# A change to a kernel

A Trainium2 kernel in Tile. Each change is traced through the code before it is run; then its result is given, and at the end why.

## The inputs

From the reference program:

~~~python
D_MODEL = 1024
BATCH = 1
SEQ = 512
DEPTH = 2
CHUNK = 64
EPS = 1e-6
NEG_INF = -1e30
N_BRANCH = 3
BR_WIDTH = 512
SGU_BLOCK = 128
SGU_GROUPS = 8
SGU_GROUP_DIM = BR_WIDTH // SGU_GROUPS
MLA_HEADS = 8
MLA_NOPE = 64
MLA_ROPE = 32
MLA_V = 64
MLA_QK = MLA_NOPE + MLA_ROPE
MLA_Q_RANK = 256
MLA_KV_RANK = 128
ROPE_BASE = 10000.0
Q_BLOCK = 128
CA_HEADS = 8
CA_HEAD_DIM = BR_WIDTH // CA_HEADS
LEFT_CHUNKS = 8
BAND = (LEFT_CHUNKS + 1) * CHUNK
REL_CLIP = 128
IN_WIDTHS = (BR_WIDTH, BR_WIDTH, BR_WIDTH,
             MLA_Q_RANK, MLA_KV_RANK, MLA_ROPE, BR_WIDTH,
             BR_WIDTH, BR_WIDTH, BR_WIDTH, BR_WIDTH,
             N_BRANCH * D_MODEL)
D_IN = sum(IN_WIDTHS)
kernel_name = "hybrid_sgu_mla_chunkattn_streaming"
_drawn_inputs = setup_inputs
def setup_inputs(seed: int = 0) -> dict:
    key = jax.random.key(seed)
    ks = jax.random.split(key, 16)
    f32 = jnp.float32
    L, D = DEPTH, D_MODEL
    nrm = lambda k, shape, s: jax.random.normal(k, shape, f32) * s
    return {
        "x": jax.random.normal(ks[0], (BATCH, SEQ, D), f32),
        "w_in": nrm(ks[1], (L, D, D_IN), D ** -0.5),
        "pre_g": 1.0 + nrm(ks[2], (L, D), 0.1),
        "post_g": 1.0 + nrm(ks[3], (L, D), 0.1),
        "sgu_ln_g": 1.0 + nrm(ks[4], (L, BR_WIDTH), 0.1),
        "sgu_ln_b": nrm(ks[5], (L, BR_WIDTH), 0.02),
        "sgu_w": nrm(ks[6], (L, SGU_GROUPS, SGU_BLOCK, SGU_BLOCK), SGU_BLOCK ** -0.5),
        "sgu_b": 1.0 + nrm(ks[7], (L, SGU_GROUPS, SGU_BLOCK), 0.1),
        "mla_q_norm_g": 1.0 + nrm(ks[8], (L, MLA_Q_RANK), 0.1),
        "mla_kv_norm_g": 1.0 + nrm(ks[9], (L, MLA_KV_RANK), 0.1),
        "mla_w_uq": nrm(ks[10], (L, MLA_Q_RANK, MLA_HEADS * MLA_QK), MLA_Q_RANK ** -0.5),
        "mla_w_ukv": nrm(ks[11], (L, MLA_KV_RANK, MLA_HEADS * (MLA_NOPE + MLA_V)), MLA_KV_RANK ** -0.5),
        "ca_rel_bias": nrm(ks[12], (L, CA_HEADS, 2 * REL_CLIP + 1), 0.5),
        "w_branch": nrm(ks[13], (L, N_BRANCH, BR_WIDTH, D), BR_WIDTH ** -0.5),
        "gate_b": nrm(ks[14], (L, N_BRANCH, D), 0.1),
        "w_out": nrm(ks[15], (L, D, D), D ** -0.5),
    }
def setup_inputs(seed=0):
    import zlib
    import numpy as np
    out = dict(_drawn_inputs(seed))
    spreads = {}
    factors = {'sgu_ln_b': 4.672, 'mla_q_norm_g': 4.733, 'mla_kv_norm_g': 2.946}
    for name, (base, spread) in spreads.items():
        noise = np.random.default_rng([zlib.crc32(name.encode()), seed]).standard_normal(out[name].shape)
        drawn = base * np.exp(spread * noise) if base else spread * noise
        out[name] = __import__('jax').numpy.asarray(drawn.astype(out[name].dtype))
    for name, factor in factors.items():
        out[name] = (out[name] * factor).astype(out[name].dtype)
    return out
~~~

## The kernel

This version passes the check below.

~~~python
from contextlib import ExitStack
import concourse.bass as bass
import concourse.tile as tile
from concourse import bass_utils, mybir
from concourse.masks import make_identity
from concourse._compat import with_exitstack
F32 = mybir.dt.float32
F32R = mybir.dt.float32r
AF = mybir.ActivationFunctionType
ALU = mybir.AluOpType
AX = mybir.AxisListType
PSUM = bass.MemoryType.PSUM
P = 128
L = 2
D = 1024
S = 512
KT = D // P
TB = S // P
BW = 512
BT = BW // P
H = 8
QK = 96
NOPE = 64
ROPE = 32
HALF = ROPE // 2
EPS = 1e-6
NEG = -1e30
PTS = 384
LAG = 3
RATES = ((8, 3.55), (18, 3.24), (26, 3.3), (32, 3.85), (35, 4.48), (40, 4.84), (99, 3.55))
def f32(ap):
    return ap.bitcast(F32)
@with_exitstack
def trunk_kernel(ctx, tc, x, wtm, wqd, wrv, wqk, wfm, wgate, wbr, wout,
                 cols, post_g, ln_g, ln_b, sgu_wt, rel, csnd, out):
    nc = tc.nc
    v_, s_, g_, t_ = nc.vector, nc.scalar, nc.gpsimd, nc.tensor
    cst = ctx.enter_context(tc.tile_pool(name="cst", bufs=1))
    wp = ctx.enter_context(tc.tile_pool(name="wp", bufs=4))
    wk = ctx.enter_context(tc.tile_pool(name="wk", bufs=1))
    sm = ctx.enter_context(tc.tile_pool(name="sm", bufs=4))
    cs = ctx.enter_context(tc.tile_pool(name="cs", bufs=1))
    psm = ctx.enter_context(tc.tile_pool(name="psm", bufs=3, space=PSUM))
    pss = ctx.enter_context(tc.tile_pool(name="pss", bufs=2, space=PSUM))
    pst = ctx.enter_context(tc.tile_pool(name="pst", bufs=2, space=PSUM))
    pso = ctx.enter_context(tc.tile_pool(name="pso", bufs=1, space=PSUM))
    dr = ctx.enter_context(tc.tile_pool(name="dr", bufs=1, space=bass.MemoryType.DRAM))
    A_h = cst.tile([P, KT, S], F32R, name="A_h")
    A_l = cst.tile([P, KT, S], F32R, name="A_l")
    mrg = cst.tile([P, KT, S], F32, name="mrg")
    YT = cst.tile([P, TB, BW], F32, name="YT")
    X = cst.tile([P, 2 * BT, S], F32R, name="X")
    QR = mrg[:, 5:7, :].rearrange("p a (c d) -> p (a c) d", d=256)
    krp = YT[:, :, 384:384 + ROPE]
    csn = YT[:, :, 416:448]
    cos, sin = csn[:, :, 0:HALF], csn[:, :, HALF:ROPE]
    vt = cst.tile([P, TB, 2 * BW], F32R, name="vt")
    PT_h = cst.tile([P, TB * PTS + P], F32R, name="PT_h")
    PT_l = cst.tile([P, TB * PTS + P], F32R, name="PT_l")
    x1 = dr.tile([S, D], F32, name="x1")
    ident = cs.tile([P, P], F32, name="ident")
    make_identity(nc, ident)
    mhalf = cs.tile([P, 1], F32, name="mhalf")
    g_.memset(mhalf, -0.5)
    ZB = 3 * PTS + 2 * P
    g_.memset(PT_h[:, ZB:ZB + P].bitcast(F32), 0.0)
    g_.memset(PT_l[:, ZB:ZB + P].bitcast(F32), 0.0)
    cnt = [0]
    def split_w(src_ap, cols, pool=True):
        return split_raw(load_raw(src_ap, cols), cols, pool)
    def load_raw(src_ap, cols):
        raw = wp.tile([P, 1024], F32, name="wraw", tag="wraw", bufs=3)
        nc.sync.dma_start(out=raw[:, :cols], in_=src_ap)
        return raw
    def after(ins, first):
        tc.add_manual_dep(ins.ins, first.ins.name,
                          mybir.DependencyInfo(mybir.DependencyClass.NoSync, mybir.DependencyReason.DATA),
                          reason="order in the queue")
    def split_raw(raw, cols, pool, first=None):
        hi = wp.tile([P, 1024], F32R, name="whi", tag="whi", bufs=4)
        lo = wp.tile([P, 1024], F32R, name="wlo", tag="wlo", bufs=4)
        s_.copy(out=hi[:, :cols], in_=raw[:, :cols])
        e = v_
        if pool:
            cnt[0] += 1
            e = g_ if cnt[0] % 2 == 0 else v_
        i = e.tensor_tensor(out=lo[:, :cols], in0=raw[:, :cols], in1=f32(hi[:, :cols]), op=ALU.subtract)
        if first is not None:
            after(i, first)
        return hi, lo
    def mm3(ps, lh, ll, rh, rl, start, stop):
        t_.matmul(out=ps, lhsT=lh, rhs=rh, start=start, stop=False)
        t_.matmul(out=ps, lhsT=lh, rhs=rl, start=False, stop=False)
        t_.matmul(out=ps, lhsT=ll, rhs=rh, start=False, stop=stop)
    def main():
        return psm.tile([P, S], F32, name="pm", tag="pm")
    def tpsum():
        return pst.tile([P, S], F32, name="pt", tag="pt")
    def small(tag, n, bufs=4):
        return sm.tile([P, n], F32, name=tag, tag=tag, bufs=bufs)
    def rstd_of(ssum, n):
        r = small("rs", 2)
        g_.tensor_scalar(out=r[:, 1:2], in0=ssum, scalar1=1.0 / n, scalar2=EPS, op0=ALU.mult, op1=ALU.add)
        g_.tensor_tensor(out=r[:, 0:1], in0=r[:, 1:2], in1=mhalf[:, 0:1], op=ALU.pow)
        return r
    def rstd_rows(ss):
        r = small("rs", 2)
        v_.scalar_tensor_tensor(out=r[:, 1:2], in0=ss[:, 0:1], scalar=EPS, in1=ss[:, 1:2], op0=ALU.add, op1=ALU.add)
        g_.tensor_tensor(out=r[:, 0:1], in0=r[:, 1:2], in1=mhalf[:, 0:1], op=ALU.pow)
        return r
    def x_rows(tb):
        return mrg[:, 2 * tb:2 * tb + 2, :]
    def qtile(nm):
        return wk.tile([P, S], F32R, name=nm, tag="qk", bufs=12)
    def bk_t(n):
        return wk.tile([P, n], F32, name="bk", tag="bk", bufs=2)
    def tmp_t():
        return wk.tile([P, S], F32, name="tmp", tag="tmp", bufs=3)
    def p_t(qb):
        return wk.tile([P, (qb + 1) * P], F32, name=f"pp{qb}", tag=f"pp{qb}", bufs=1)
    def norm_x(tb, c):
        xr = x_rows(tb)
        ss = small("ss", 2)
        j = tmp_t()
        for hf in range(2):
            s_.activation(out=j, in_=xr[:, hf, :], func=AF.Square, scale=D ** -0.5, accum_out=ss[:, hf:hf + 1])
        r = rstd_rows(ss)
        for hf in range(2):
            xs = tmp_t()
            i = v_.tensor_scalar(out=xs, in0=xr[:, hf, :], scalar1=r[:, 0:1], scalar2=None, op0=ALU.mult)
            pt = tpsum()
            for k in range(4):
                t_.transpose(pt[:, k * P:(k + 1) * P], xs[:, k * P:(k + 1) * P], ident)
            for k in range(4):
                d = hf * 4 + k
                sl = (slice(None), d, slice(tb * P, (tb + 1) * P))
                pg = c["pre"][:, d:d + 1]
                s_.activation(out=A_h[sl], in_=pt[:, k * P:(k + 1) * P], func=AF.Copy, scale=pg)
                v_.scalar_tensor_tensor(out=A_l[sl], in0=pt[:, k * P:(k + 1) * P], scalar=pg,
                                        in1=f32(A_h[sl]), op0=ALU.mult, op1=ALU.subtract)
        return i
    def load_consts(l):
        t = cs.tile([P, 4 * KT + H + 3], F32, name=f"col_{l}")
        nc.sync.dma_start(out=t, in_=cols[l])
        c = {"pre": t[:, 0:KT], "gb": t[:, KT:4 * KT], "sb": t[:, 4 * KT:4 * KT + H], "mg": t[:, 4 * KT + H:]}
        c["gbh"] = cs.tile([P, 3 * KT], F32, name=f"gbh_{l}")
        g_.tensor_scalar(out=c["gbh"], in0=c["gb"], scalar1=0.5, scalar2=None, op0=ALU.mult)
        return c
    def tm_unit(pieces, n, tb, c0=0, c1=None):
        c1 = n if c1 is None else c1
        ps = main()
        tbs = slice(tb * P, (tb + 1) * P)
        for j, (hi, lo) in enumerate(pieces):
            for kk in range(2):
                kt = 2 * j + kk
                cs = slice(kk * n + c0, kk * n + c1)
                mm3(ps[:, :c1 - c0], A_h[:, kt, tbs], A_l[:, kt, tbs], hi[:, cs], lo[:, cs], kt == 0, kt == KT - 1)
        return ps
    def fm_unit(src, done):
        hi, lo = split_w(src, 1024)
        ps = main()
        for kt in range(KT):
            mm3(ps, hi[:, kt * P:(kt + 1) * P], lo[:, kt * P:(kt + 1) * P],
                A_h[:, kt, :], A_l[:, kt, :], kt == 0, kt == KT - 1)
            if kt == KT // 2 - 1:
                yield 2.56
        done(ps)
        yield 2.56
    def split_ps(hi, lo, ps, scale=None):
        if scale is None:
            s_.copy(out=hi, in_=ps)
            v_.tensor_tensor(out=lo, in0=ps, in1=f32(hi), op=ALU.subtract)
        else:
            s_.activation(out=hi, in_=ps, func=AF.Copy, scale=scale)
            v_.scalar_tensor_tensor(out=lo, in0=ps, scalar=scale, in1=f32(hi), op0=ALU.mult, op1=ALU.subtract)
    def silu2(ps, long):
        th = tmp_t()
        s_.activation(out=th, in_=ps, func=AF.Tanh, scale=0.5)
        zs = wk.tile([P, S], F32, name="zs", tag="zs", bufs=2) if long else th
        v_.scalar_tensor_tensor(out=zs, in0=th, scalar=1.0, in1=ps, op0=ALU.add, op1=ALU.mult)
        return zs
    def yb_pair():
        return (wk.tile([P, S], F32R, name="ybh", tag="ybh", bufs=4),
                wk.tile([P, S], F32R, name="ybl", tag="ybl", bufs=4))
    def x_pair(k):
        return X[:, k, :], X[:, BT + k, :]
    def gate_units(l, c, i, ys, last):
        for m in range(KT):
            ths = []
            def tanh(ps):
                th = tmp_t()
                s_.activation(out=th, in_=ps, func=AF.Tanh, scale=0.5,
                              bias=c["gbh"][:, i * KT + m:i * KT + m + 1])
                ths.append(th)
            yield from fm_unit(wgate[l, i * KT + m], tanh)
            th = ths[0]
            bh, bl = split_w(wbr[l, i, m], BW)
            pb = main()
            for kt in range(BT):
                mm3(pb, bh[:, kt * P:(kt + 1) * P], bl[:, kt * P:(kt + 1) * P],
                    ys[kt][0], ys[kt][1], kt == 0, kt == BT - 1)
            if i == 0:
                v_.scalar_tensor_tensor(out=mrg[:, m, :], in0=th, scalar=1.0, in1=pb, op0=ALU.add, op1=ALU.mult)
            else:
                v_.scalar_tensor_tensor(out=th, in0=th, scalar=1.0, in1=pb, op0=ALU.add, op1=ALU.mult)
                e = v_ if last else g_
                e.tensor_tensor(out=mrg[:, m, :], in0=mrg[:, m, :], in1=th, op=ALU.add)
            yield 2.56
    def sgu_v(l):
        lng = wk.tile([P, S], F32, name="lng", tag="zs", bufs=2)
        lnb = wk.tile([P, S], F32, name="lnb", tag="zs", bufs=2)
        nc.sync.dma_start(out=lng, in_=ln_g[l:l + 1, :].broadcast_to([P, BW]))
        nc.sync.dma_start(out=lnb, in_=ln_b[l:l + 1, :].broadcast_to([P, BW]))
        pv = [split_w(wtm[l, 0, j], 1024, False) for j in range(4)]
        for tb in range(TB):
            ps = tm_unit(pv, BW, tb)
            st = small("bn", 10, 2)
            mv, r = st[:, 6:8], st[:, 9:10]
            v_.bn_stats(out=st[:, 0:6], in_=ps)
            v_.bn_aggr(out=mv, in_=st[:, 0:6])
            g_.tensor_scalar(out=st[:, 8:9], in0=mv[:, 1:2], scalar1=EPS, scalar2=None, op0=ALU.add)
            g_.tensor_tensor(out=r, in0=st[:, 8:9], in1=mhalf[:, 0:1], op=ALU.pow)
            vn = tmp_t()
            v_.scalar_tensor_tensor(out=vn, in0=ps, scalar=mv[:, 0:1], in1=lng, op0=ALU.subtract, op1=ALU.mult)
            v_.scalar_tensor_tensor(out=vn, in0=vn, scalar=r, in1=lnb, op0=ALU.mult, op1=ALU.add)
            hi, lo = x_pair(tb)
            s_.copy(out=hi, in_=vn)
            v_.tensor_tensor(out=lo, in0=vn, in1=f32(hi), op=ALU.subtract)
            yield 5.1
    def sgu_w(l):
        raw = wp.tile([P, 1024], F32, name="wraw", tag="wraw", bufs=3)
        nc.sync.dma_start(out=raw, in_=sgu_wt[l])
        g_.affine_select(out=raw.rearrange("p (g t) -> p g t", g=H), in_=raw.rearrange("p (g t) -> p g t", g=H),
                         pattern=[[0, H], [1, P]], compare_op=ALU.is_ge, fill=0.0, base=0, channel_multiplier=-1)
        wh, wl = PT_h[:, 0:1024], PT_l[:, 0:1024]
        s_.copy(out=wh, in_=raw)
        v_.tensor_tensor(out=wl, in0=raw, in1=f32(wh), op=ALU.subtract)
    def sgu_mix(l, c):
        wh, wl = PT_h[:, 0:1024], PT_l[:, 0:1024]
        for g in range(H):
            gs = slice(g * P, (g + 1) * P)
            cs = slice(g * 64, (g + 1) * 64)
            ps = pss.tile([P, S], F32, name="ps_s", tag="ps_s")
            po = ps[:, 0:TB * 64].rearrange("p (b c) -> p b c", b=TB)
            mm3(po, wh[:, gs], wl[:, gs], X[:, 0:BT, cs], X[:, BT:2 * BT, cs], True, True)
            s_.activation(out=mrg[:, 0:TB, cs], in_=po, func=AF.Identity, bias=c["sb"][:, g:g + 1])
            if g % 4 == 3:
                yield 1.3
    def sgu_u(l):
        pu = [split_w(wtm[l, 1, j], 1024, False) for j in range(4)]
        for tb in range(TB):
            ps = tm_unit(pu, BW, tb)
            v_.tensor_tensor(out=mrg[:, tb, :], in0=ps, in1=mrg[:, tb, :], op=ALU.mult)
            yield 5.1
    def sgu_zy(l, ys):
        pz = [split_w(wtm[l, 2, j], 1024, False) for j in range(4)]
        def turn(tb):
            pt = tpsum()
            for k in range(BT):
                t_.transpose(pt[:, k * P:(k + 1) * P], mrg[:, tb, k * P:(k + 1) * P], ident)
            tbs = slice(tb * P, (tb + 1) * P)
            split_ps(X[:, 0:BT, tbs], X[:, BT:2 * BT, tbs], pt.rearrange("p (k t) -> p k t", k=BT))
        for tb in range(TB):
            ps = tm_unit(pz, BW, tb)
            if tb > 0:
                turn(tb - 1)
            zs = silu2(ps, False)
            v_.tensor_tensor(out=mrg[:, tb, :], in0=mrg[:, tb, :], in1=zs, op=ALU.mult)
            yield 5.4
        ys += [x_pair(k) for k in range(BT)]
        turn(TB - 1)
        yield 0.4
    def ca_qk(l, kind, p, qk):
        a, b = qtile("qa"), qtile("qb")
        kl = (qtile("kl"), qtile("kl")) if kind else None
        qk[(kind, p)] = (a, b, kl)
        lo, hi = slice(0, 64), slice(64, 128)
        def done(ps):
            if kind == 0:
                for t, r, o in ((a, lo, hi), (b, hi, lo)):
                    s_.activation(out=t[r], in_=ps[r], func=AF.Copy, scale=0.125)
                    v_.scalar_tensor_tensor(out=t[o], in0=ps[r], scalar=0.125, in1=f32(t[r]),
                                            op0=ALU.mult, op1=ALU.subtract)
            else:
                for t, u, r, o in ((a, kl[0], lo, hi), (b, kl[1], hi, lo)):
                    s_.copy(out=t[r], in_=ps[r])
                    v_.tensor_tensor(out=u[r], in0=ps[r], in1=f32(t[r]), op=ALU.subtract)
                    s_.copy(out=t[o], in_=ps[r])
                    g_.tensor_copy(out=u[o], in_=u[r])
        yield from fm_unit(wfm[l, kind * 4 + p], done)
    def z_unit(l, kind, p, zd):
        def done(ps):
            zd[p] = silu2(ps, True)
        yield from fm_unit(wfm[l, kind * 4 + p], done)
    def norm_p(pp, n, se, rc):
        v_.reciprocal(out=rc, in_=se)
        v_.tensor_scalar(out=pp[:, :n], in0=pp[:, :n], scalar1=rc, scalar2=None, op0=ALU.mult)
    def turn_p(pp, qb):
        n = (qb + 1) * P
        pt = tpsum()
        for kb in range(qb + 1):
            t_.transpose(pt[:, kb * P:(kb + 1) * P], pp[:, kb * P:(kb + 1) * P], ident)
        src = pt[:, :n].rearrange("p (k q) -> p k q", k=qb + 1)
        def dst(T):
            b = T[:, qb * P:(qb + 1) * P]
            return bass.AP(b.tensor, b.offset, [list(b.ap[0]), [PTS, qb + 1], [1, P]])
        s_.copy(out=dst(PT_h), in_=src)
        v_.tensor_tensor(out=dst(PT_l), in0=src, in1=f32(dst(PT_h)), op=ALU.subtract)
    def av(h):
        po = pso.tile([P, S], F32, name="po", tag="po")
        for kb in range(TB):
            q0 = min(kb, 2) * P
            n = S - q0
            o = kb * PTS + q0
            lv = vt[:, kb, h * P:(h + 1) * P]
            t_.matmul(out=po[:, q0:], lhsT=lv, rhs=PT_h[:, o:o + n], start=kb == 0, stop=False)
            t_.matmul(out=po[:, q0:], lhsT=lv, rhs=PT_l[:, o:o + n], start=False, stop=kb == TB - 1)
        return po
    def add_halves(po, yo, j):
        tt = tmp_t()
        s_.copy(out=tt[0:64], in_=po[64:128])
        v_.tensor_tensor(out=yo[64 * j:64 * j + 64], in0=po[0:64], in1=tt[0:64], op=ALU.add)
    def finish_y(yo, zs, y, e):
        e.tensor_tensor(out=yo, in0=yo, in1=zs, op=ALU.mult)
        s_.copy(out=y[0], in_=yo)
        v_.tensor_tensor(out=y[1], in0=yo, in1=f32(y[0]), op=ALU.subtract)
        return y
    def split_v(tb, hs, ps_v, nh):
        dv = vt[:, tb, hs * P:(hs + nh) * P].rearrange("p (h s c) -> p h s c", s=2, c=64)
        s_.copy(out=dv[:, :, 0, :], in_=ps_v)
        v_.tensor_tensor(out=dv[:, :, 1, :], in0=ps_v, in1=f32(dv[:, :, 0, :]), op=ALU.subtract)
    def ca_v(l):
        pc = [split_w(wtm[l, 3, j], 1024, False) for j in range(4)]
        for tb in range(TB):
            ps = tm_unit(pc, BW, tb)
            split_v(tb, 0, ps.rearrange("p (h c) -> p h c", c=64), H)
            yield 5.1
    def ca_bias(l, h):
        bias = bk_t(S)
        nc.sync.dma_start(out=bias, in_=rel[l, h])
        g_.memset(bias[0:64, S - 64:S], NEG)
        return bias
    def ca_p(h, qb, q, k, bias):
        j = h % 2
        qs = slice(qb * P, (qb + 1) * P)
        n = (qb + 1) * P
        nn = max(n, 256)
        ps = pss.tile([P, S], F32, name="ps_s", tag="ps_s")
        t_.matmul(out=ps[:, :nn], lhsT=q[j][:, qs], rhs=k[j][:, :nn], start=True, stop=False)
        t_.matmul(out=ps[:, :nn], lhsT=q[j][:, qs], rhs=k[2][j][:, :nn], start=False, stop=True)
        pp = p_t(qb)
        st = small("st", 4)
        mx, nm, se = st[:, 0:1], st[:, 1:2], st[:, 2:3]
        v_.tensor_tensor_reduce(out=pp[:, :n], in0=ps[:, :n], in1=bias[:, S - n:S], scale=1.0, scalar=-3e38,
                                op0=ALU.add, op1=ALU.max, accum_out=mx)
        v_.tensor_scalar(out=nm, in0=mx, scalar1=-1.0, scalar2=None, op0=ALU.mult)
        s_.activation(out=pp[:, :n], in_=pp[:, :n], func=AF.Exp, bias=nm, accum_out=se)
        norm_p(pp, n, st[:, 2:3], st[:, 3:4])
        return pp
    def mla_p(h, qb, t, r, krs):
        a, b, kl = t
        qs = slice(qb * P, (qb + 1) * P)
        n = (qb + 1) * P
        nn = max(n, 256)
        ps = pss.tile([P, S], F32, name="ps_s", tag="ps_s")
        t_.matmul(out=ps[:, :nn], lhsT=a[:, qs], rhs=b[:, :nn], start=True, stop=False)
        t_.matmul(out=ps[:, :nn], lhsT=a[:, qs], rhs=kl[:, :nn], start=False, stop=False)
        t_.matmul(out=ps[:, :nn], lhsT=r[:, qs], rhs=krs[:, :nn], start=False, stop=True)
        v_.memset(ps[0:64, n - 64:n], NEG)
        st = small("st", 4)
        nm, se = st[:, 1:2], st[:, 2:3]
        v_.tensor_reduce(out=nm, in_=ps[:, :n], axis=AX.X, op=ALU.max, negate=True)
        pp = p_t(qb)
        s_.activation(out=pp[:, :n], in_=ps[:, :n], func=AF.Exp, bias=nm, accum_out=se)
        norm_p(pp, n, st[:, 2:3], st[:, 3:4])
        return pp
    def rope(e, x1_, x2_, cs, sn, view):
        ts = [tmp_t(), tmp_t()]
        tv = [view(ts[i // 2][:, (i % 2) * 256:(i % 2) * 256 + 256]) for i in range(4)]
        e.tensor_tensor(out=tv[0], in0=x1_, in1=cs, op=ALU.mult)
        e.tensor_tensor(out=tv[1], in0=x2_, in1=sn, op=ALU.mult)
        e.tensor_tensor(out=tv[2], in0=x1_, in1=sn, op=ALU.mult)
        e.tensor_tensor(out=tv[3], in0=x2_, in1=cs, op=ALU.mult)
        e.tensor_tensor(out=x1_, in0=tv[0], in1=tv[1], op=ALU.subtract)
        e.tensor_tensor(out=x2_, in0=tv[2], in1=tv[3], op=ALU.add)
    def mla_down(l, st, raws, first=None):
        pc = [split_raw(raws[j], 832, False, first) if j < len(raws) else split_w(wqd[l, j], 832, False) for j in range(4)]
        for tb in range(TB):
            ps = tm_unit(pc, 416, tb)
            ss = small("ss", 2)
            j = tmp_t()
            s_.activation(out=j[:, 0:256], in_=ps[:, 0:256], func=AF.Square, accum_out=ss[:, 0:1])
            s_.activation(out=j[:, 256:384], in_=ps[:, 256:384], func=AF.Square, accum_out=ss[:, 1:2])
            s_.copy(out=krp[:, tb, :], in_=ps[:, 384:416])
            rq = rstd_of(ss[:, 0:1], 256)
            rk = rstd_of(ss[:, 1:2], 128)
            v_.tensor_scalar(out=YT[:, tb, 0:256], in0=ps[:, 0:256], scalar1=rq[:, 0:1], scalar2=None, op0=ALU.mult)
            v_.tensor_scalar(out=YT[:, tb, 256:384], in0=ps[:, 256:384], scalar1=rk[:, 0:1], scalar2=None,
                             op0=ALU.mult)
            yield 4.2
        rope(g_, krp[:, :, 0:HALF], krp[:, :, HALF:ROPE], cos, sin,
             lambda t: t[:, 0:64].rearrange("p (a b) -> p a b", b=HALF))
    def mla_c(c, st):
        ct = []
        for k in range(3):
            pt = tpsum()
            for tb in range(TB):
                t_.transpose(pt[:, tb * P:(tb + 1) * P], YT[:, tb, k * P:(k + 1) * P], ident)
            y = yb_pair()
            mg = c["mg"][:, k:k + 1]
            s_.activation(out=y[0], in_=pt, func=AF.Copy, scale=mg)
            v_.scalar_tensor_tensor(out=y[1], in0=pt, scalar=mg, in1=f32(y[0]), op0=ALU.mult, op1=ALU.subtract)
            ct.append(y)
            yield 0.3
        st["ct"] = ct
    def mla_rope(l, st):
        ct = st["ct"]
        wh, wl = split_w(wrv[l], 1024, False)
        for tb in range(TB):
            tbs = slice(tb * P, (tb + 1) * P)
            ps = main()
            for kt in range(2):
                ks = slice(kt * 256, (kt + 1) * 256)
                mm3(ps[:, 0:256], ct[kt][0][:, tbs], ct[kt][1][:, tbs], wh[:, ks], wl[:, ks], kt == 0, kt == 1)
            s_.copy(out=QR[:, tb, :], in_=ps[:, 0:256])
            if tb % 2 == 1:
                yield 1.3
        qv = QR.rearrange("p t (h c) -> p t h c", c=ROPE)
        sh = [P, TB, 4, HALF]
        for hh in range(2):
            q4 = qv[:, :, hh * 4:hh * 4 + 4, :]
            rope(v_, q4[:, :, :, 0:HALF], q4[:, :, :, HALF:ROPE],
                 cos.unsqueeze(2).broadcast_to(sh), sin.unsqueeze(2).broadcast_to(sh),
                 lambda t: t.rearrange("p (a h b) -> p a h b", h=4, b=HALF))
        for tb in range(TB):
            ps = main()
            mm3(ps, ct[2][0][:, tb * P:(tb + 1) * P], ct[2][1][:, tb * P:(tb + 1) * P],
                wh[:, 512:1024], wl[:, 512:1024], True, True)
            split_v(tb, 0, ps.rearrange("p (h c) -> p h c", c=64), H)
            yield 0.64
        krs = wk.tile([P, S], F32R, name="krs", tag="bk", bufs=2)
        pt = tpsum()
        for tb in range(TB):
            t_.transpose(pt[0:ROPE, tb * P:(tb + 1) * P], krp[:, tb, :], ident)
        s_.copy(out=krs[0:32], in_=pt[0:32])
        v_.tensor_tensor(out=krs[64:96], in0=pt[0:32], in1=f32(krs[0:32]), op=ALU.subtract)
        s_.copy(out=krs[32:64], in_=pt[0:32])
        g_.tensor_copy(out=krs[96:128], in_=krs[64:96])
        st["krs"] = krs
        for hh in range(2):
            pt = tpsum()
            for tb in range(TB):
                t_.transpose(pt[:, tb * P:(tb + 1) * P], QR[:, tb, hh * P:(hh + 1) * P], ident)
            split_ps(YT[:, 2 * hh, :].bitcast(F32R), YT[:, 2 * hh + 1, :], pt, QK ** -0.5)
            yield 0.5
    def rope_stack(h, d):
        r = qtile("qr")
        hh, j = divmod(h, 4)
        rs = slice(j * 32, j * 32 + 32)
        v_.tensor_copy(out=r[0:32], in_=YT[rs, 2 * hh, :])
        s_.copy(out=r[32:64], in_=YT[rs, 2 * hh + 1, :])
        g_.tensor_copy(out=r[64:128], in_=r[0:64])
        d[h] = r
    def mla_heads(p, q, k, scale, d, rd):
        lo, hi = slice(0, 64), slice(64, 128)
        for h, r, o in ((0, lo, hi), (1, hi, lo)):
            a, b = qtile("qa"), qtile("ka")
            split_ps(a[r], a[o], q[r], scale)
            s_.copy(out=b[r], in_=k[r])
            s_.copy(out=b[o], in_=k[r])
            if h == 0:
                rope_stack(2 * p, rd)
            kl = qtile("kl")
            v_.tensor_tensor(out=kl[r], in0=k[r], in1=f32(b[r]), op=ALU.subtract)
            g_.tensor_copy(out=kl[o], in_=kl[r])
            d[2 * p + h] = (a, b, kl)
    def mla_pair(l, p, st, d, rd):
        ct = st["ct"]
        wh, wl = split_w(wqk[l, p], 384, False)
        ps = main()
        for kt in range(2):
            ks = slice(kt * P, (kt + 1) * P)
            mm3(ps, wh[:, ks], wl[:, ks], ct[kt][0], ct[kt][1], kt == 0, kt == 1)
        pk = main()
        mm3(pk, wh[:, 256:384], wl[:, 256:384], ct[2][0], ct[2][1], True, True)
        if p < 3:
            mla_heads(p, ps, pk, QK ** -0.5, d, rd)
        else:
            s_.activation(out=mrg[:, 5, :], in_=ps, func=AF.Copy, scale=QK ** -0.5)
            s_.copy(out=mrg[:, 6, :], in_=pk)
            del st["ct"]
        yield 1.92
    def run(gen):
        r = None
        for r in gen:
            pass
        return r
    def step(gen):
        return next(gen, None)
    raws = []
    for tb in range(TB):
        for hf in range(2):
            nc.sync.dma_start(out=x_rows(tb)[:, hf, :], in_=x[tb * P:(tb + 1) * P, hf * 512:(hf + 1) * 512])
        if tb == 0:
            cl = [load_consts(0)]
            raws += [load_raw(wqd[0, j], 832) for j in range(2)]
        if tb == 1:
            raws.append(load_raw(wqd[0, 2], 832))
    first = norm_x(0, cl[0])
    norm_x(1, cl[0])
    dgen = None
    for l in range(L):
        c = cl[l]
        qk, zc, zb, st = {}, {}, {}, {}
        ya, yc, yb = [], [], []
        if l == 0:
            dgen = mla_down(l, st, raws, first)
            del raws
            step(dgen)
            norm_x(2, c)
            norm_x(3, c)
            cl.append(load_consts(1))
        else:
            st = st1
        nc.sync.dma_start(out=csn, in_=csnd)
        run(dgen)
        sgu_w(l)
        vgen = sgu_v(l)
        step(vgen)
        run(mla_c(c, st))
        run(vgen)
        run(z_unit(l, 3, 0, zb))
        bq, br = {}, {}
        rgen = mla_rope(l, st)
        step(rgen)
        step(rgen)
        step(rgen)
        run(z_unit(l, 3, 1, zb))
        run(rgen)
        xgen = sgu_mix(l, c)
        step(xgen)
        run(mla_pair(l, 0, st, bq, br))
        run(xgen)
        ugen = sgu_u(l)
        step(ugen)
        step(ugen)
        rope_stack(1, br)
        ga = gate_units(l, c, 0, ya, False)
        gb = gate_units(l, c, 1, yb, False)
        gc = gate_units(l, c, 2, yc, True)
        def part(g, n, k=3):
            for _ in range(k * n):
                yield next(g)
        units = [(0, ugen), (3, mla_pair(l, 1, st, bq, br)), (0, sgu_zy(l, ya)),
                 (11, mla_pair(l, 2, st, bq, br)), (11, mla_pair(l, 3, st, bq, br)), (11, z_unit(l, 3, 2, zb)), (0, part(ga, 3)), (19, z_unit(l, 3, 3, zb)),
                 (0, part(ga, 2)), (26, part(ga, 1)), (27, ca_qk(l, 0, 0, qk)), (27, ca_qk(l, 1, 0, qk)),
                 (26, part(ga, 1)),
                 (31, ca_qk(l, 0, 1, qk)), (31, ca_qk(l, 1, 1, qk)), (35, ca_v(l)), (35, part(ga, 1)),
                 (35, z_unit(l, 2, 0, zc)), (39, ca_qk(l, 0, 2, qk)), (39, ca_qk(l, 1, 2, qk)), (35, part(gb, 2)),
                 (35, z_unit(l, 2, 1, zc)), (47, ca_qk(l, 0, 3, qk)), (47, ca_qk(l, 1, 3, qk)), (35, part(gb, 2)),
                 (43, z_unit(l, 2, 2, zc)), (35, part(gb, 2)), (51, z_unit(l, 2, 3, zc)), (35, part(gb, 2)),
                 (60, part(gc, 2, 1))]
        credit = 0.0
        pps, bias, yo = {}, {}, None
        NS = 16 * TB
        for i in range(NS + LAG + 1):
            h, qb = divmod(i, TB)
            if h < H:
                pps[i] = mla_p(h, qb, bq[h], br[h], st["krs"])
                if qb == TB - 1:
                    del bq[h], br[h]
            elif h < 2 * H:
                p = (h - H) // 2
                pps[i] = ca_p(h - H, qb, qk[(0, p)], qk[(1, p)], bias[h - H])
                if qb == TB - 1:
                    del bias[h - H]
                    if h % 2 == 1:
                        del qk[(0, p)], qk[(1, p)]
            if H <= h + 1 < 2 * H and qb == 1:
                bias[h + 1 - H] = ca_bias(l, h + 1 - H)
            if i == 20:
                mla_heads(3, mrg[:, 5, :], mrg[:, 6, :], None, bq, br)
            if i in (8, 16, 24):
                rope_stack(h + 1, br)
            ha, qa = divmod(i - LAG - 1, TB)
            if i > LAG and qa == TB - 1:
                p = (ha % H) // 2
                if ha % 2 == 0:
                    yo = wk.tile([P, S], F32, name="yo", tag="yo", bufs=1)
                add_halves(av(ha % H), yo, ha % 2)
                if ha % 2 == 1:
                    if ha < H:
                        yb.append(finish_y(yo, zb.pop(p), yb_pair(), g_))
                    else:
                        yc.append(finish_y(yo, zc.pop(p), x_pair(p), v_ if p == 3 else g_))
            if LAG <= i < NS + LAG:
                turn_p(pps.pop(i - LAG), (i - LAG) % TB)
            credit += next(r for n, r in RATES if i < n)
            while credit > 0 and units and units[0][0] <= i:
                t = next(units[0][1], None)
                if t is None:
                    units.pop(0)
                else:
                    credit -= t
        for u in units:
            run(u[1])
        run(gc)
        for m in range(KT):
            s_.activation(out=A_h[:, m, :], in_=mrg[:, m, :], func=AF.Copy, scale=0.25)
            v_.scalar_tensor_tensor(out=A_l[:, m, :], in0=mrg[:, m, :], scalar=0.25, in1=f32(A_h[:, m, :]),
                                    op0=ALU.mult, op1=ALU.subtract)
        pg = []
        for hf in range(2):
            t = bk_t(S)
            nc.sync.dma_start(out=t, in_=post_g[l:l + 1, hf * 512:(hf + 1) * 512].broadcast_to([P, 512]))
            pg.append(t)
        xsrc, xdst = (x, x1) if l == 0 else (x1, out)
        sss = []
        for tb in range(TB):
            nc.sync.dma_start(out=x_rows(tb), in_=xsrc[tb * P:(tb + 1) * P, :].rearrange("p (a b) -> p a b", a=2))
        for hf in range(2):
            po = [split_w(wout[l, hf, j], 1024, False) for j in range(4)]
            for tb in range(TB):
                parts = [(0, 256), (256, 512)] if (l, hf, tb) == (L - 1, 1, TB - 1) else [(0, 512)]
                if hf == 0:
                    sss.append(small("sso", 3))
                ss = sss[tb]
                o = YT[:, tb, :] if hf == 0 else tmp_t()
                for k, (c0, c1) in enumerate(parts):
                    ps = tm_unit(po, BW, tb, c0, c1)[:, :c1 - c0]
                    if hf == 1 and l < L - 1 and tb > 0:
                        norm_x(tb - 1, cl[l + 1])
                    s_.activation(out=tmp_t()[:, :c1 - c0], in_=ps, func=AF.Square, scale=D ** -0.5,
                                  accum_out=ss[:, hf + k:hf + k + 1])
                    v_.tensor_tensor(out=o[:, c0:c1], in0=ps, in1=pg[hf][:, c0:c1], op=ALU.mult)
                if hf == 0:
                    continue
                if len(parts) == 2:
                    v_.tensor_tensor(out=ss[:, 1:2], in0=ss[:, 1:2], in1=ss[:, 2:3], op=ALU.add)
                r = rstd_rows(ss)
                xr = x_rows(tb)
                for k, src in enumerate((YT[:, tb, :], o)):
                    v_.scalar_tensor_tensor(out=xr[:, k, :], in0=src, scalar=r[:, 0:1], in1=xr[:, k, :],
                                            op0=ALU.mult, op1=ALU.add)
                    nc.sync.dma_start(out=xdst[tb * P:(tb + 1) * P, k * 512:(k + 1) * 512], in_=xr[:, k, :])
        if l < L - 1:
            st1 = {}
            dgen = mla_down(l + 1, st1, [])
            step(dgen)
            norm_x(TB - 1, cl[l + 1])
_INS = ['x', 'wtm', 'wqd', 'wrv', 'wqk', 'wfm', 'wgate', 'wbr', 'wout', 'cols', 'post_g', 'ln_g', 'ln_b',
        'sgu_wt', 'rel', 'csnd']
_OUTS = [((512, 1024), 'float32')]
def _layout(i):
    import numpy as np
    x = np.asarray(i['x'])
    w = np.asarray(i['w_in'])
    def tm(a, n):
        K = a.shape[1]
        return a.reshape(L, K // 256, 2, P, n).transpose(0, 1, 3, 2, 4).reshape(L, K // 256, P, 2 * n)
    def fm(a):
        K, M = a.shape[1:]
        return a.reshape(L, K // P, P, M // P, P).transpose(0, 3, 2, 1, 4).reshape(L, M // P, P, K)
    r = {'x': x.reshape(S, D)}
    r['wtm'] = np.stack([tm(w[:, :, a:a + 512], 512) for a in (512, 0, 1024, 3488)], 1)
    r['wqd'] = tm(w[:, :, 1536:1952], 416)
    r['wfm'] = fm(np.concatenate([w[:, :, a:a + 512] for a in (2464, 2976, 4000, 1952)], 2))
    r['wgate'] = fm(w[:, :, 4512:])
    uq = np.asarray(i['mla_w_uq'])
    uq = np.asarray(i['mla_w_uq']).reshape(L, 2, P, H, QK).transpose(0, 2, 1, 3, 4)
    ukv = np.asarray(i['mla_w_ukv']).reshape(L, P, H, 2, 64)
    r['wrv'] = np.concatenate([uq[..., NOPE:].reshape(L, P, 512), ukv[:, :, :, 1].reshape(L, P, 512)], 2)
    r['wqk'] = np.concatenate([uq[..., :NOPE].reshape(L, P, 2, 4, P).transpose(0, 3, 1, 2, 4).reshape(L, 4, P, 256),
                               ukv[:, :, :, 0].reshape(L, P, 4, P).transpose(0, 2, 1, 3)], 3)
    wb = np.asarray(i['w_branch'])
    r['wbr'] = wb.reshape(L, 3, BT, P, KT, P).transpose(0, 1, 4, 3, 2, 5).reshape(L, 3, KT, P, BW)
    wo = np.asarray(i['w_out'])
    r['wout'] = np.stack([tm(wo[:, :, h * 512:(h + 1) * 512], 512) for h in range(2)], 1)
    def col(a):
        return a.reshape(L, -1, P).transpose(0, 2, 1)
    r['cols'] = np.concatenate([col(np.asarray(i['pre_g'])), col(np.asarray(i['gate_b']).reshape(L, 3 * D)),
                                np.asarray(i['sgu_b']).transpose(0, 2, 1), col(np.asarray(i['mla_q_norm_g'])),
                                col(np.asarray(i['mla_kv_norm_g']))], 2)
    r['post_g'] = np.asarray(i['post_g'])
    r['ln_g'] = np.asarray(i['sgu_ln_g'])
    r['ln_b'] = np.asarray(i['sgu_ln_b'])
    r['sgu_wt'] = np.asarray(i['sgu_w']).transpose(0, 3, 1, 2).reshape(L, P, H * P)
    d = 384 + np.arange(P)[:, None] - np.arange(S)[None, :]
    r['rel'] = np.asarray(i['ca_rel_bias'])[:, :, np.clip(d, -128, 128) + 128]
    inv = (np.float32(10000.0) ** (-np.arange(HALF, dtype=np.float32) / np.float32(HALF))).astype(np.float32)
    ang = np.arange(S, dtype=np.float32)[:, None] * inv[None, :]
    r['csnd'] = np.concatenate([f(ang).astype(np.float32).reshape(TB, P, HALF).transpose(1, 0, 2)
                                for f in (np.cos, np.sin)], 2)
    return r
def kernel(**inputs):
    import numpy as _np
    import concourse.bacc as _bacc
    import concourse.tile as _tile
    from concourse import mybir as _mybir
    from concourse.bass_utils import run_bass_kernel_spmd as _run
    lay = _layout(inputs)
    nc = _bacc.Bacc("TRN2", target_bir_lowering=False, num_devices=1)
    arrays, args = {}, []
    for name in _INS:
        a = _np.ascontiguousarray(lay[name])
        arrays[f"in_{name}_dram"] = a
        args.append(nc.dram_tensor(f"in_{name}_dram", a.shape, _mybir.dt.from_np(a.dtype), kind="ExternalInput").ap())
    for i, (shape, dtype) in enumerate(_OUTS):
        dt = _mybir.dt.from_np(_np.dtype(dtype))
        args.append(nc.dram_tensor(f"out_{i}_dram", shape, dt, kind="ExternalOutput").ap())
    with _tile.TileContext(nc) as tc:
        trunk_kernel(tc, *args)
    r = _run(nc, [arrays], core_ids=[0])
    return r.results[0]["out_0_dram"].reshape(1, S, D)
~~~

## The check

Each version is built for the chip and then run in the instruction-level simulator with its race detector on. The run must end, and the outputs must be finite and agree with the reference within bounds. A version can fail by a data race, a semaphore race, a deadlock, NaN or inf, wrong values, a read of memory that it has not written, or a refusal by the build. The simulator fills memory that was never written with NaN and refuses most reads of bytes that still belong to an earlier tile. Tile gives a tile its slot at its first write; tiles of one tag take their slots in the order in which the code first writes them, while other ready work may be reordered; a deadlock over slots is found when the kernel is built.

## Change 1, to the kernel above

~~~diff
--- before.py
+++ after.py
@@ -34,7 +34,21 @@
 def trunk_kernel(ctx, tc, x, wtm, wqd, wrv, wqk, wfm, wgate, wbr, wout,
                  cols, post_g, ln_g, ln_b, sgu_wt, rel, csnd, out):
     nc = tc.nc
-    v_, s_, g_, t_ = nc.vector, nc.scalar, nc.gpsimd, nc.tensor
+    strict = [False]
+    class Ordered:
+        def __init__(self, engine):
+            self.engine, self.last = engine, None
+        def __getattr__(self, name):
+            f = getattr(self.engine, name)
+            def call(*args, **kw):
+                i = f(*args, **kw)
+                if strict[0]:
+                    if self.last is not None:
+                        after(i, self.last)
+                    self.last = i
+                return i
+            return call
+    v_, s_, g_, t_ = [Ordered(e) for e in (nc.vector, nc.scalar, nc.gpsimd, nc.tensor)]
     cst = ctx.enter_context(tc.tile_pool(name="cst", bufs=1))
     wp = ctx.enter_context(tc.tile_pool(name="wp", bufs=4))
     wk = ctx.enter_context(tc.tile_pool(name="wk", bufs=1))
@@ -139,14 +153,47 @@
                 v_.scalar_tensor_tensor(out=A_l[sl], in0=pt[:, k * P:(k + 1) * P], scalar=pg,
                                         in1=f32(A_h[sl]), op0=ALU.mult, op1=ALU.subtract)
         return i
+    def pre_rows(c):
+        ts = []
+        for hf in range(2):
+            pt = tpsum()
+            for k in range(4):
+                t_.transpose(pt[:, k * P:(k + 1) * P],
+                             c["pre"][:, hf * 4 + k:hf * 4 + k + 1].broadcast_to([P, P]), ident)
+            ts.append(f_tile("pre"))
+            (v_.tensor_copy if hf == 0 else s_.copy)(out=ts[hf], in_=pt)
+        return ts
+    def f_tile(nm):
+        return wk.tile([P, S], F32, name=nm, tag="qk", bufs=12)
+    def row_squares(tb):
+        ss = small("ss", 2)
+        for hf in range(2):
+            s_.activation(out=f_tile("sq"), in_=x_rows(tb)[:, hf, :], func=AF.Square, scale=D ** -0.5,
+                          accum_out=ss[:, hf:hf + 1])
+        return ss
+    def row_scale(tb, r, pre):
+        xs = [f_tile("xs"), f_tile("xs")]
+        for hf in range(2):
+            v_.scalar_tensor_tensor(out=xs[hf], in0=x_rows(tb)[:, hf, :], scalar=r[:, 0:1], in1=pre[hf],
+                                    op0=ALU.mult, op1=ALU.mult)
+        return xs
+    def row_turn(tb, rows):
+        for hf, xs in enumerate(rows):
+            pt = tpsum()
+            for k in range(4):
+                t_.transpose(pt[:, k * P:(k + 1) * P], xs[:, k * P:(k + 1) * P], ident)
+            pv = pt.rearrange("p (k t) -> p k t", k=4)
+            sl = (slice(None), slice(hf * 4, hf * 4 + 4), slice(tb * P, (tb + 1) * P))
+            s_.copy(out=A_h[sl], in_=pv)
+            v_.tensor_tensor(out=A_l[sl], in0=pv, in1=f32(A_h[sl]), op=ALU.subtract)
     def load_consts(l):
         t = cs.tile([P, 4 * KT + H + 3], F32, name=f"col_{l}")
         nc.sync.dma_start(out=t, in_=cols[l])
         c = {"pre": t[:, 0:KT], "gb": t[:, KT:4 * KT], "sb": t[:, 4 * KT:4 * KT + H], "mg": t[:, 4 * KT + H:]}
         c["gbh"] = cs.tile([P, 3 * KT], F32, name=f"gbh_{l}")
-        g_.tensor_scalar(out=c["gbh"], in0=c["gb"], scalar1=0.5, scalar2=None, op0=ALU.mult)
+        c["op"] = g_.tensor_scalar(out=c["gbh"], in0=c["gb"], scalar1=0.5, scalar2=None, op0=ALU.mult)
         return c
-    def tm_unit(pieces, n, tb, c0=0, c1=None):
+    def tm_unit(pieces, n, tb, c0=0, c1=None, mid=None):
         c1 = n if c1 is None else c1
         ps = main()
         tbs = slice(tb * P, (tb + 1) * P)
@@ -155,6 +202,8 @@
                 kt = 2 * j + kk
                 cs = slice(kk * n + c0, kk * n + c1)
                 mm3(ps[:, :c1 - c0], A_h[:, kt, tbs], A_l[:, kt, tbs], hi[:, cs], lo[:, cs], kt == 0, kt == KT - 1)
+            if j == 1 and mid is not None:
+                mid()
         return ps
     def fm_unit(src, done):
         hi, lo = split_w(src, 1024)
@@ -206,6 +255,7 @@
                 e = v_ if last else g_
                 e.tensor_tensor(out=mrg[:, m, :], in0=mrg[:, m, :], in1=th, op=ALU.add)
             yield 2.56
+    last_v = [None]
     def sgu_v(l):
         lng = wk.tile([P, S], F32, name="lng", tag="zs", bufs=2)
         lnb = wk.tile([P, S], F32, name="lnb", tag="zs", bufs=2)
@@ -224,16 +274,19 @@
             v_.scalar_tensor_tensor(out=vn, in0=ps, scalar=mv[:, 0:1], in1=lng, op0=ALU.subtract, op1=ALU.mult)
             v_.scalar_tensor_tensor(out=vn, in0=vn, scalar=r, in1=lnb, op0=ALU.mult, op1=ALU.add)
             hi, lo = x_pair(tb)
-            s_.copy(out=hi, in_=vn)
+            last_v[0] = s_.copy(out=hi, in_=vn)
             v_.tensor_tensor(out=lo, in0=vn, in1=f32(hi), op=ALU.subtract)
             yield 5.1
     def sgu_w(l):
         raw = wp.tile([P, 1024], F32, name="wraw", tag="wraw", bufs=3)
         nc.sync.dma_start(out=raw, in_=sgu_wt[l])
-        g_.affine_select(out=raw.rearrange("p (g t) -> p g t", g=H), in_=raw.rearrange("p (g t) -> p g t", g=H),
+        i = g_.affine_select(out=raw.rearrange("p (g t) -> p g t", g=H), in_=raw.rearrange("p (g t) -> p g t", g=H),
                          pattern=[[0, H], [1, P]], compare_op=ALU.is_ge, fill=0.0, base=0, channel_multiplier=-1)
+        after(i, g_.last)
+        return raw, i
+    def sgu_w_split(raw):
         wh, wl = PT_h[:, 0:1024], PT_l[:, 0:1024]
-        s_.copy(out=wh, in_=raw)
+        after(s_.copy(out=wh, in_=raw), last_v[0])
         v_.tensor_tensor(out=wl, in0=raw, in1=f32(wh), op=ALU.subtract)
     def sgu_mix(l, c):
         wh, wl = PT_h[:, 0:1024], PT_l[:, 0:1024]
@@ -383,23 +436,72 @@
         e.tensor_tensor(out=tv[3], in0=x2_, in1=cs, op=ALU.mult)
         e.tensor_tensor(out=x1_, in0=tv[0], in1=tv[1], op=ALU.subtract)
         e.tensor_tensor(out=x2_, in0=tv[2], in1=tv[3], op=ALU.add)
-    def mla_down(l, st, raws, first=None):
-        pc = [split_raw(raws[j], 832, False, first) if j < len(raws) else split_w(wqd[l, j], 832, False) for j in range(4)]
-        for tb in range(TB):
-            ps = tm_unit(pc, 416, tb)
-            ss = small("ss", 2)
-            j = tmp_t()
-            s_.activation(out=j[:, 0:256], in_=ps[:, 0:256], func=AF.Square, accum_out=ss[:, 0:1])
-            s_.activation(out=j[:, 256:384], in_=ps[:, 256:384], func=AF.Square, accum_out=ss[:, 1:2])
-            s_.copy(out=krp[:, tb, :], in_=ps[:, 384:416])
-            rq = rstd_of(ss[:, 0:1], 256)
-            rk = rstd_of(ss[:, 1:2], 128)
-            v_.tensor_scalar(out=YT[:, tb, 0:256], in0=ps[:, 0:256], scalar1=rq[:, 0:1], scalar2=None, op0=ALU.mult)
-            v_.tensor_scalar(out=YT[:, tb, 256:384], in0=ps[:, 256:384], scalar1=rk[:, 0:1], scalar2=None,
-                             op0=ALU.mult)
-            yield 4.2
+    def down_out(tb, ps):
+        ss = small("ss", 2)
+        j = tmp_t()
+        s_.activation(out=j[:, 0:256], in_=ps[:, 0:256], func=AF.Square, accum_out=ss[:, 0:1])
+        s_.activation(out=j[:, 256:384], in_=ps[:, 256:384], func=AF.Square, accum_out=ss[:, 1:2])
+        s_.copy(out=krp[:, tb, :], in_=ps[:, 384:416])
+        rq = rstd_of(ss[:, 0:1], 256)
+        rk = rstd_of(ss[:, 1:2], 128)
+        v_.tensor_scalar(out=YT[:, tb, 0:256], in0=ps[:, 0:256], scalar1=rq[:, 0:1], scalar2=None, op0=ALU.mult)
+        v_.tensor_scalar(out=YT[:, tb, 256:384], in0=ps[:, 256:384], scalar1=rk[:, 0:1], scalar2=None,
+                         op0=ALU.mult)
+    def down_rope():
         rope(g_, krp[:, :, 0:HALF], krp[:, :, HALF:ROPE], cos, sin,
              lambda t: t[:, 0:64].rearrange("p (a b) -> p a b", b=HALF))
+    def mla_down(l, st):
+        pc = [split_w(wqd[l, j], 832, False) for j in range(4)]
+        for tb in range(TB):
+            down_out(tb, tm_unit(pc, 416, tb))
+            yield 4.2
+        down_rope()
+    def split_first(raw):
+        hi = wp.tile([P, 1024], F32R, name="whi", tag="whi", bufs=4)
+        lo = wp.tile([P, 1024], F32R, name="wlo", tag="wlo", bufs=4)
+        for t, c0, n in raw:
+            s_.copy(out=hi[:, c0:c0 + n], in_=t[:, :n])
+        def rest():
+            for t, c0, n in raw:
+                cs = slice(c0, c0 + n)
+                v_.tensor_tensor(out=lo[:, cs], in0=t[:, :n], in1=f32(hi[:, cs]), op=ALU.subtract)
+        return (hi, lo), rest
+    def first_down(c, raws):
+        strict[0] = True
+        ss = row_squares(0)
+        r = rstd_rows(ss)
+        pre = pre_rows(c)
+        xs = row_scale(0, r, pre)
+        pc, rest = [], []
+        for j in range(4):
+            if j == 3:
+                ss = row_squares(1)
+            w, f = split_first(raws[j])
+            pc.append(w)
+            if j < 3:
+                f()
+            if j == 0:
+                row_turn(0, xs)
+        r = rstd_rows(ss)
+        f()
+        xs = row_scale(1, r, pre)
+        ss = row_squares(2)
+        r = rstd_rows(ss)
+        ps = tm_unit(pc, 416, 0)
+        row_turn(1, xs)
+        xs = row_scale(2, r, pre)
+        down_out(0, ps)
+        ss = row_squares(3)
+        r = rstd_rows(ss)
+        xs3 = row_scale(3, r, pre)
+        ps = tm_unit(pc, 416, 1, mid=lambda: row_turn(2, xs))
+        down_out(1, ps)
+        ps = tm_unit(pc, 416, 2, mid=lambda: row_turn(3, xs3))
+        down_out(2, ps)
+        ps = tm_unit(pc, 416, 3)
+        strict[0] = False
+        down_out(3, ps)
+        down_rope()
     def mla_c(c, st):
         ct = []
         for k in range(3):
@@ -503,32 +605,36 @@
             nc.sync.dma_start(out=x_rows(tb)[:, hf, :], in_=x[tb * P:(tb + 1) * P, hf * 512:(hf + 1) * 512])
         if tb == 0:
             cl = [load_consts(0)]
-            raws += [load_raw(wqd[0, j], 832) for j in range(2)]
+            raws += [[(load_raw(wqd[0, j], 832), 0, 832)] for j in range(2)]
         if tb == 1:
-            raws.append(load_raw(wqd[0, 2], 832))
-    first = norm_x(0, cl[0])
-    norm_x(1, cl[0])
+            raws.append([(load_raw(wqd[0, 2], 832), 0, 832)])
+            raws.append([(bk_t(S), k * 416, 416) for k in range(2)])
+            for t, c0, n in raws[3]:
+                nc.sync.dma_start(out=t[:, :n], in_=wqd[0, 3, :, c0:c0 + n])
     dgen = None
     for l in range(L):
         c = cl[l]
         qk, zc, zb, st = {}, {}, {}, {}
         ya, yc, yb = [], [], []
         if l == 0:
-            dgen = mla_down(l, st, raws, first)
+            nc.sync.dma_start(out=csn, in_=csnd)
+            first_down(c, raws)
             del raws
-            step(dgen)
-            norm_x(2, c)
-            norm_x(3, c)
-            cl.append(load_consts(1))
         else:
+            nc.sync.dma_start(out=csn, in_=csnd)
             st = st1
-        nc.sync.dma_start(out=csn, in_=csnd)
-        run(dgen)
-        sgu_w(l)
+        if l > 0:
+            run(dgen)
+        sw, op = sgu_w(l)
         vgen = sgu_v(l)
         step(vgen)
         run(mla_c(c, st))
+        step(vgen)
+        sgu_w_split(sw)
         run(vgen)
+        if l == 0:
+            cl.append(load_consts(1))
+            after(cl[1]["op"], op)
         run(z_unit(l, 3, 0, zb))
         bq, br = {}, {}
         rgen = mla_rope(l, st)
@@ -645,7 +751,7 @@
                     nc.sync.dma_start(out=xdst[tb * P:(tb + 1) * P, k * 512:(k + 1) * 512], in_=xr[:, k, :])
         if l < L - 1:
             st1 = {}
-            dgen = mla_down(l + 1, st1, [])
+            dgen = mla_down(l + 1, st1)
             step(dgen)
             norm_x(TB - 1, cl[l + 1])
 _INS = ['x', 'wtm', 'wqd', 'wrv', 'wqk', 'wfm', 'wgate', 'wbr', 'wout', 'cols', 'post_g', 'ln_g', 'ln_b',
~~~

### Trace

1. Hunks in order.
 - `Ordered` wraps the four engines. While `strict[0]` is set, each call gets an edge from that engine's previous call.
 - `pre_rows`, `f_tile`, `row_squares`, `row_scale` and `row_turn` are new. They touch tag `qk` (12 slots), tag `pt` (2 banks), and `A_h`, `A_l`.
 - `load_consts` stores `c["op"]`, and `tm_unit` gains `mid`.
 - `sgu_v` records `last_v`. `sgu_w` is cut into load plus select, and `sgu_w_split`; this touches tag `wraw` (3) and `PT_h`, `PT_l`.
 - `mla_down` is refactored into `down_out` and `down_rope`; `split_first` and `first_down` are new.
 - The prologue loads a fourth weight piece into two `bk` tiles.
 - Layer 0 runs `first_down`, the `csnd` DMA is issued earlier there, and `load_consts(1)` moves after `run(vgen)`.

2. Names. `call` uses `after`, a later `def` in the same function, bound before any strict call. `engine` and `last` are set in `__init__`, so `__getattr__` is not entered for them. `g_.last` is read in `sgu_w` after `first_down` has made strict Pool calls, so it is not None in layer 0. In layer 1 it is still that old instruction, already earlier in the Pool queue. `last_v[0]` holds the tb=1 copy after the second `step(vgen)`. `cl[1]` exists before the layer-0 tail uses `cl[l + 1]`. The remaining `mla_down` call uses the new two-argument signature.

3. `pre_rows`. `c["pre"][:, d:d+1].broadcast_to([P, P])` has element [p, j] = pre[p, d]. Its transpose has element [i, p] = pre[p, d] for every i. Four such blocks fill 512 fp32 columns, exactly one 2 KiB bank. Tile hf then holds features hf*512 to hf*512+511 on every row, which matches `x_rows(tb)[:, hf, :]`. The transpose is fp32 to fp32 PSUM, and step 0 is a readable free-dimension pattern. The Trainium skill ("TensorE: Matmul & The Clock Gate") gives `out = in.T @ identity`, with no contiguity requirement for data. VectorE and ScalarE may both read PSUM for the copies.

4. `row_scale` and `row_turn`. The value is x·r·pre, where the old code formed (x·r) transposed times pre: the same number apart from rounding. In `row_turn`, `pt` viewed as [P,4,128] goes to `A_h[:, hf*4:hf*4+4, tb*128:...]`. For hf=1 that is kt 4..7, as in `norm_x`. The low part is `pv - f32(A_h[sl])`, with one PSUM input. The operands start on partition 0, so no quadrant question arises.

5. Are all four rows turned before use? tb0 is turned after the split of piece 0, before `tm_unit(pc, 416, 0)`. tb1 is turned after that unit and before unit 1. tb2 is turned in the `mid` of unit 1 and tb3 in the `mid` of unit 2. The `xs` seen by the first lambda is row 2's list, since `xs = row_scale(2, ...)` precedes it and the third row uses `xs3`. `mid` fires after j=1, inside an open accumulation group. The transposes write `pst` banks while the group sits in a `psm` bank, and a zero region is confined to its own bank, so the partial sum survives. Each A write is to a different tb slice from the one being multiplied.

6. Weights. Pieces 0..2 are 832 columns. Piece 3 is `wqd[0, 3, :, 0:416]` and `416:832` in two [P,512] tiles, copied to `hi[:, 0:416]` and `hi[:, 416:832]`. `tm_unit` with n=416 reads exactly those halves. In the loop `f()` runs at j=0,1,2; the j=3 `f` runs after `rstd_rows`, before unit 0. Thus every `lo` is written before it is read. The `cs` inside `rest` is local. `bk` has two slots, both free at the start, and `krs` comes later.

7. Tag `qk` in `first_down`: sq0 (2), pre (2), xs0 (2), sq1 (2), xs1 (2), sq2 (2), xs2 (2), sq3 (2), xs3 (2), so 18 tiles on 12 slots. Could sq3 need a slot held by pre? Tiles 15 and 16 under blind rotation would land on the slots of tiles 3 and 4, the pre tiles, whose last reader is `row_scale(3)`, itself waiting for sq3. That would be a cycle. The described scheduler takes slots from a free pool, however. At sq3 the live tiles are pre (2) and xs2 (2), at most a few more, while sq0, xs0, sq1 and sq2 have no remaining accessor. A free slot exists, so this cycle is not formed.

8. Tag `wraw` with the deferred split. The sgu raw tile is held from its DMA until `sgu_w_split`, which is ordered behind the tb=1 copy. That copy needs all four `pv` pieces, each passing through `wraw`. Three slots minus one held leaves two; each `pv` raw is freed after its hi copy and lo subtract, which depend on nothing in the sgu split. Pieces 2 and 3 reuse the slots of pieces 0 and 1. Strict rotation would have closed a loop at piece 2; the free pool does not. `z_unit` loads come after pieces 2 and 3 in code, so they cannot take those slots earlier.

9. Other slots in strict order. `pt`: each tile is consumed before the second next one. `pm`: unit 0 is read by `down_out(0)` before units 1 and 2, with three banks. `ss` and `rs`: four slots, and at most two or three are live. `tmp`: one per `down_out`. `whi` and `wlo`: exactly four each, released after unit 3, then taken by `sgu_v`. Since strict edges follow code order and slot needs are met by earlier code, the chains add no backward edge.

10. Could a NoSync edge erase a real dependence? Adjacent pairs exist: on VectorE the pre[0] copy then the row-0 multiply reading `pre[0]`, and on Pool `rstd_of`'s add then pow. The Trainium skill ("VectorE: DVE Perf Modes") says such a same-engine read needs a semaphore. The per-instruction hook records RAW itself, and `add_manual_dep` is described as recording an edge. How a duplicate pair is merged is in lines not printed, so it remains a residual risk rather than a finding.

11. Moved pieces. The `csnd` DMA fills YT columns 416:448, which `down_out` (0:384 and 384:416) does not touch; `down_rope` reads it afterwards. In layer 1 it still precedes `run(dgen)`. `sgu_w_split` writes `PT_h[:, 0:1024]`, clear of the zero block at 1408..1535, before `sgu_mix` reads it. All x rows in `mrg` are read by `row_squares` and `row_scale` before `QR` and `sgu_mix` overwrite them, under tracked WAR. `after(cl[1]["op"], op)` points forward in the Pool queue. SBUF does not grow, since existing tags are reused at the same sizes.

12. Weighing. No wrong index, missing writer or illegal operand was found. The riskiest new access is the sgu raw tile held across the `pv` loads, closed by free-pool allocation with two remaining `wraw` slots; next is sq3 beside the live pre tiles. If the forecast fails, a slot deadlock at build is the likeliest failure, then a race from merged edges. The forecast is a pass.

Verdict before the run: it passes the check (chance of passing: 77 in 100).

### Result

The version passed the check.

## Why change 1 passed

A near version read memory that it had not written, or went out of bounds:

~~~text
RuntimeError: Attempt to read data for sbuf tensor YT_87 (id: 9) accessed memory that's uninitialized
~~~

From that version to this one:

~~~diff
--- before.py
+++ after.py
@@ -283,4 +283,5 @@
         i = g_.affine_select(out=raw.rearrange("p (g t) -> p g t", g=H), in_=raw.rearrange("p (g t) -> p g t", g=H),
                          pattern=[[0, H], [1, P]], compare_op=ALU.is_ge, fill=0.0, base=0, channel_multiplier=-1)
+        after(i, g_.last)
         return raw, i
     def sgu_w_split(raw):
@@ -617,9 +618,10 @@
         ya, yc, yb = [], [], []
         if l == 0:
+            nc.sync.dma_start(out=csn, in_=csnd)
             first_down(c, raws)
             del raws
         else:
+            nc.sync.dma_start(out=csn, in_=csnd)
             st = st1
-        nc.sync.dma_start(out=csn, in_=csnd)
         if l > 0:
             run(dgen)
~~~

The easiest place to break was the rotary table. `cos` and `sin` are views of `csn = YT[:, :, 416:448]`. In layer 0 only `nc.sync.dma_start(out=csn, in_=csnd)` writes those columns before they are read: `down_out` writes 0:384 through VectorE and 384:416 through `krp`.

The old `mla_down` was a generator. `step(dgen)` ran its first block, the DMA came next, and `run(dgen)` reached the rope afterwards. `first_down` is a plain function that ends in `down_rope()`, so every read of `cos` and `sin` by `down_rope` is traced inside the call. Here the DMA line stands before `first_down(c, raws)`, and the read depends on it.

The near version kept that DMA after the whole `if`/`else`. Its rope came first in program order, with no earlier writer, and the message names an uninitialized read of `YT_87`. The message does not name the reader. The moved line fills only columns 416:448 of `YT`, and `down_rope` inside `first_down` is the only layer-0 code before the near version's DMA that reads them. The other differing line, `after(i, g_.last)`, adds only an order edge and writes no bytes.

The deciding rule: by the check a version can fail by a read of memory that it has not written, and outside loops Tile by itself ties a read only to a write that stands earlier in the code. In layer 1 the DMA precedes `run(dgen)` in both versions.

The trace in hindsight. Step 11 decided it: `csnd` fills 416:448, `down_out` stays in 0:416, and `down_rope` reads afterwards. It did not say that `first_down` no longer pauses as the generator did, which is what made the move necessary, and step 12 ranked two slot questions above it.

The recount agrees: 18 `qk` tiles on 12 slots, tiles 15 and 16 facing the `pre` pair under rotation, zero block 1408..1535.

Steps 7 and 8 leaned on free-pool slot choice; the build formed no such deadlock. Step 10 rested on unseen merging of a NoSync edge with a data edge; the simulator reported no race, and the chip was not run.

To carry over. When a generator that pauses between blocks becomes a plain call, check that every load once issued during a pause, here `csnd` into `csn`, now stands before the call that reads it.
